# A change to a kernel

A Trainium2 kernel in raw Bass. Each change is traced through the code before it is run; then its result is given, and at the end why.

## The inputs

From the reference program:

~~~python
D_MODEL = 1024
BATCH = 1
SEQ = 512
DEPTH = 1
MIX_WIDTH = D_MODEL
HEAD_DIM = 64
ATT_WIDTH = MIX_WIDTH // 2
ATT_HEADS = ATT_WIDTH // HEAD_DIM
IDX_HEADS = 4
IDX_DIM = HEAD_DIM
TOPK_MAX = 256
Q_BLOCK = 128
ROPE_THETA = 10000.0
INDEXER_SCALE = (IDX_HEADS ** -0.5) * (IDX_DIM ** -0.5)
SSD_WIDTH = MIX_WIDTH - ATT_WIDTH
SSD_HEAD_DIM = 64
SSD_HEADS = SSD_WIDTH // SSD_HEAD_DIM
SSD_GROUPS = 2
D_STATE = 64
CONV_WIDTH = 4
CONV_CH = SSD_WIDTH + 2 * SSD_GROUPS * D_STATE
CHUNK = 128
N_GROUPS_MOE = 4
EXPERTS_PER_GROUP = 4
N_EXPERTS = N_GROUPS_MOE * EXPERTS_PER_GROUP
TOP_K_IN_GROUP = 2
EXPERT_FF = 256
ALPHA = (2 * DEPTH) ** 0.25
BETA = (8 * DEPTH) ** -0.25
LN_EPS = 1e-5
IN_SPLIT_SIZES = (ATT_WIDTH, HEAD_DIM, HEAD_DIM, IDX_HEADS * IDX_DIM, IDX_DIM, IDX_HEADS, SSD_WIDTH, CONV_CH, SSD_HEADS)
IN_WIDTH = sum(IN_SPLIT_SIZES)
IN_SPLIT_POINTS = tuple(int(v) for v in np.cumsum(IN_SPLIT_SIZES)[:-1])
DEPTH_2 = 2
MEM_LEN = 256
RNN_WIDTH = D_MODEL
def setup_inputs(seed=0):
    out = dict(first_inputs(seed))
    for name, value in second_inputs(seed + 1).items():
        if name != "x":
            out[name + "_2"] = value
    return out
def setup_inputs(seed=0):
    import zlib
    import numpy as np
    out = dict(_drawn_inputs(seed))
    spreads = {}
    factors = {'conv_b': 5.777,
     'b_route_group': 18.599,
     'b_route_expert': 8.0,
     'conv_b_2': 6.6,
     'b_rg_2': 200.0,
     'b_ig_2': 64.0,
     'sinks_2': 24.508}
    for name, (base, spread) in spreads.items():
        noise = np.random.default_rng([zlib.crc32(name.encode()), seed]).standard_normal(out[name].shape)
        drawn = base * np.exp(spread * noise) if base else spread * noise
        out[name] = jnp.asarray(drawn.astype(out[name].dtype))
    for name, factor in factors.items():
        out[name] = (out[name] * factor).astype(out[name].dtype)
    return out
~~~

## The kernel

This version passes the check below. Parts that the changes do not touch are left out, as marked.

~~~python
from collections import Counter
from contextlib import ExitStack
import numpy as np
import concourse.bass as bass
from concourse import mybir
ALU = mybir.AluOpType
ACT = mybir.ActivationFunctionType
F32 = mybir.dt.float32
F32R = mybir.dt.float32r
I32 = mybir.dt.int32
AX = mybir.AxisListType
P = 128
# ... lines 13 to 15 left out
KD = D // P
# ... lines 17 to 26 left out
LAYERS, MEM = 2, 256
# ... lines 28 to 31 left out
SLAB, RING = 1024, 3
TAIL = 3
# ... lines 34 to 37 left out
SLABS = L_BASE + LAYERS * N_LAYER
# ... lines 39 to 51 left out
PHASE_SEMS = (
    "params_landed",
# ... lines 54 to 56 left out
    "banks_read",
    "transposed",
    "hi_ready", "lo_ready",
    "chunk_ready",
    "small_products", "turned",
    "scores", "scores_read", "maxima",
    "probs",
    "sums_inverted", "divided", "divided_too",
# ... lines 65 to 71 stand in the diff
    "sp_in", "sp_exp", "sp_sum", "sp_log", "sp_done",
    "cumulated", "decay_in", "decays", "tokens_x",
    "cb_products", "decay_masked", "decay_exp", "decayed",
    "chunk_products", "state_ready",
    "gate_in", "gate_exp",
    "gates_full", "ups_full",
    "silu_done", "hidden", "hidden_hi", "hidden_lo",
    "first_half_summed",
# ... lines 80 to 121 left out
def build(nc, A, out):
    KB = 1024
    top = [(nc.sbuf_base + 63) // 64 * 64]
    def place(name, shape, dtype=F32, offset=None):
        size = 4 * int(np.prod(shape[1:]))
        if offset is None:
# ... lines 128 to 132 left out
    w_raw = place("w_raw", [P, RING, SLAB])
    w_hi = place("w_hi", [P, RING, SLAB], F32R)
    w_lo = place("w_lo", [P, RING, SLAB], F32R)
# ... lines 136 to 138 left out
    x_hi = place("x_hi", [P, KD, T], F32R)
    x_lo = place("x_lo", [P, KD, T], F32R)
# ... lines 141 to 144 left out
    gain_f = place("gain_f", [P, 2, KD])
# ... lines 146 to 159 left out
    vbuf = place("vbuf", [P, 2, T])
# ... lines 161 to 180 left out
    at = 0
# ... lines 182 to 185 left out
    ps = nc.alloc_psum_tensor("ps", [P, 8, 512], F32)
# ... lines 187 to 239 left out
    kvs = nc.dram_tensor("kvs", (LAYERS, KV_UNITS // LAYERS, P, T), F32, kind="Internal").ap()
# ... lines 241 to 312 left out
    with ExitStack() as ctx:
# ... lines 314 to 319 left out
        raw_landed = [sem(f"raw_landed{i}") for i in range(RING)]
        hi_done, lo_done, slab_used = sem("hi_done"), sem("lo_done"), sem("slab_used")
# ... lines 322 to 337 left out
            def at(self, more):
                return self.n + more
# ... lines 340 to 342 left out
            def at(self, name, more):
                return self.n[name] + more
            def passed(self, **counts):
                self.n.update(counts)
        NORM = dict(summed=NT, variance=NT, shift_ready=NT - 1, deviation=NT, normalised=NT - 1, last_normalised=1)
# ... lines 348 to 394 left out
        def _(sync):
            slab = Count()
            def load(src):
                slot = slab.n % RING
                if slab.n >= RING:
                    sync.wait_ge(lo_done, slab.at(1 - RING))
                k, n = src.shape[1], src.shape[2]
                sync.dma_start(w_raw[:, slot, :k * n].rearrange("p (k n) -> p k n", k=k), src)\
                    .then_inc(raw_landed[slot], 16)
# ... lines 404 to 410 left out
            for n, src in enumerate(slabs_first()):
                if n == N_IN - RING:
                    sync.dma_start(mt[:, :, :], A["mem_2"][0].rearrange("(t p) d -> p t d", p=P)).then_inc(mem_landed, 16)
                if n == N_IN + RING:
                    sync.wait_ge(slab_used, N_IN)
# ... lines 416 to 444 left out
            sync.wait_ge(slab_used, N_FIRST)
# ... lines 446 to 476 left out
            for l in range(LAYERS):
# ... lines 478 to 485 left out
        def _(pool):
            def low(slot, value):
                pool.wait_ge(hi_done, value)
                pool.tensor_tensor(w_lo[:, slot, :], w_raw[:, slot, :], w_hi[:, slot, :].bitcast(F32),
                                   ALU.subtract).then_inc(lo_done, 1)
# ... lines 491 to 494 left out
            for n in range(N_FIRST):
                low(n % RING, n + 1)
# ... lines 497 to 504 left out
            for n in range(N_FIRST, SLABS):
                low(n % RING, n + 1)
# ... lines 507 to 512 left out
        def _(pe):
# ... lines 514 to 517 left out
            def mm(o, a, b, first=True, last=True, inc=None):
                ins = pe.matmul(o, a, b, start=first, stop=last)
                if inc is not None:
                    assert not used_later[0]
                    ins.then_inc(s[inc], 1)
                elif used_later[0]:
                    ins.then_inc(slab_used, 1)
                    used_later[0] = False
                return ins
            def flip(o, a, inc=None):
                n = a.shape[0]
                ins = pe.transpose(o, a, ident[:n, :n])
                if inc is not None:
                    assert not used_later[0]
                    ins.then_inc(s[inc], 1)
                elif used_later[0]:
                    ins.then_inc(slab_used, 1)
                    used_later[0] = False
            def flush():
                if used_later[0]:
                    pe.drain().then_inc(slab_used, 1)
# ... lines 539 to 546 left out
            def take():
                pe.wait_ge(lo_done, slab.at(1))
                slab.n += 1
                return (slab.n - 1) % RING
            def three(o, ah, al, bh, bl, first, last, inc=None):
                mm(o, ah, bh, first, False)
                mm(o, al, bh, False, False)
                return mm(o, ah, bl, False, last, inc)
            def three_t(o, xh, xl, wh, wl, first, last, inc=None):
                mm(o, xh, wh, first, False)
                mm(o, xh, wl, False, False)
                return mm(o, xl, wh, False, last, inc)
            def pair_f(banks, xh, xl, width=256, nt=T, inc="products", follow=False, ready=None):
# ... lines 560 to 563 left out
                for h in range(2):
                    slot = take()
                    for c, kk in order:
                        m = (P, width - P)[c]
                        k, col, end = 4 * h + kk, kk * width + c * P, kk == 3
                        if follow and c == 0:
                            pe.wait_ge(s["lo_ready"], done.at("lo_ready", k + 1))
                        if ready is not None and c == 0:
                            ready(k)
                        ins = three(ps[:m, banks[c], 0:nt], w_hi[:, slot, col:col + m], w_lo[:, slot, col:col + m],
                                    xh[:, k, 0:nt], xl[:, k, 0:nt], k == 0, k == 7,
                                    inc if (h == 1 and end) else None)
                        if h == 0 and (c, kk) == order[-1]:
                            ins.then_inc(slab_used, 1)
                used_later[0] = True
            def rows_t(xh, xl, n, norm=True, tiles=(0, 1, 2, 3), ready=None):
                def part(t, k, slot, half):
# ... lines 581 to 584 left out
                    return three_t(ps[:, 2 * t + half, :], xh[:, k, tk], xl[:, k, tk], w_hi[:, slot, wk],
                                   w_lo[:, slot, wk], k == 0, k == n - 1, inc)
                def both(t, k, slot):
                    if ready is not None:
                        ready(k, t)
                    part(t, k, slot, 0)
                    return part(t, k, slot, 1)
                single = n - TAIL
                for k in range(single):
                    slot = take()
                    for t in tiles:
                        ins = both(t, k, slot)
                    ins.then_inc(slab_used, 1)
                a, b = take(), take()
                for t in (0, 1):
# ... lines 600 to 610 stand in the diff
                pe.drain().then_inc(slab_used, TAIL - 1)
            def narrow(bank, width, follow=False):
                slot = take()
                for k in range(KD):
                    col = k * width
                    if follow:
                        pe.wait_ge(s["lo_ready"], k + 1)
                    three(ps[:, bank, :], w_hi[:, slot, col:col + P], w_lo[:, slot, col:col + P], x_hi[:, k, :],
                          x_lo[:, k, :], k == 0, k == KD - 1, "narrow_products" if k == KD - 1 else None)
# ... lines 620 to 652 left out
            def to_features(src, tiles=NT, second=None):
                for k in range(KD):
                    if second is not None and k == KD // 2:
# ... lines 656 to 659 left out
            def normed_to_features(banks_in_use=True):
# ... lines 661 to 666 left out
                for t in range(NT - 1):
                    pe.wait_ge(s["normalised"], done.at("normalised", t + 1))
# ... lines 669 to 671 left out
                pe.wait_ge(s["last_normalised"], done.at("last_normalised", 1))
# ... lines 673 to 676 left out
            def attention(units, width, sc, pt, scores_of, values_of, by_head=False, beside=None):
                last = len(units) - 1
                def scores(u):
                    if u > last:
# ... lines 681 to 709 left out
                for u in range(last + 1):
                    transposes(u)
                    scores(u + 2)
                    if beside is not None:
                        beside(u)
                    if u >= 1:
                        values(u - 1)
                values(last)
# ... lines 718 to 720 left out
            pair_f((0, 1), x_hi, x_lo, follow=True)
            pair_f((2, 3), x_hi, x_lo)
            pair_f((4, 5), x_hi, x_lo)
# ... lines 724 to 749 left out
            pair_f((4, 5), x_hi, x_lo)
# ... lines 751 to 761 left out
            pair_f((0, 1), x_hi, x_lo)
# ... lines 763 to 767 left out
            pair_f((2, 3), x_hi, x_lo)
# ... lines 769 to 772 left out
            pair_f((0, 1), x_hi, x_lo)
# ... lines 774 to 777 left out
            for j in range(4):
                slot = take()
                for t in range(NT):
                    for kk in range(2):
                        k, tk, wk = 2 * j + kk, slice(t * P, t * P + P), slice(kk * 512, kk * 512 + 512)
                        ins = three_t(ps[:, Z_BANK[t], :], x_hi[:, k, tk], x_lo[:, k, tk], w_hi[:, slot, wk],
                                      w_lo[:, slot, wk], k == 0, k == 7, "products" if k == 7 else None)
                if j < 3:
                    ins.then_inc(slab_used, 1)
            pe.drain().then_inc(slab_used, 1)
# ... lines 788 to 794 left out
            beside = (f for f in range(8) for _ in kv_steps(f))
            def memory_beside(u):
                if u < 12:
                    if u and u % 3 == 0:
                        pe.wait_ge(kv_out, u // 3)
                    for _ in range(5 if u % 3 else 6):
                        next(beside)
# ... lines 802 to 806 left out
            attention(UNITS1, width1, sc1, pt1, scores1, lambda unit, h, j: vt1[:, j, :], by_head=True,
                      beside=memory_beside)
# ... lines 809 to 854 left out
            pe.wait_ge(s["lo_ready"], 1)
# ... lines 856 to 860 left out
            pe.wait_ge(s["hi_ready"], NT)
            for k in range(KD):
                pe.wait_ge(s["hi_ready"], k + 1)
# ... lines 864 to 964 left out
            for l in range(LAYERS):
# ... lines 966 to 977 left out
                pair_f((0, 1), x_hi, x_lo, follow=True)
                pair_f((2, 3), x_hi, x_lo)
# ... lines 980 to 985 left out
                pair_f((4, 5), x_hi, x_lo)
# ... lines 987 to 990 left out
                pair_f((0, 1), x_hi, x_lo)
# ... lines 992 to 995 left out
                pair_f((2, 3), x_hi, x_lo)
# ... lines 997 to 999 left out
                last = len(UNITS2) - 1
                def window_scores(u):
                    if u > last:
# ... lines 1003 to 1037 left out
                def gates_beside():
                    for n in range(KD):
                        c = n % 2
                        pe.wait_ge(s["evacuated"], done.at("evacuated", 9 + n))
                        for k in range(KD):
# ... lines 1043 to 1046 left out
                            slot, cols = slots[k // 4], slice((k % 4) * 256 + c * P, (k % 4) * 256 + c * P + P)
                            ins = three(ps[:, 2 + c, :], w_hi[:, slot, cols], w_lo[:, slot, cols], x_hi[:, k, :],
                                        x_lo[:, k, :], k == 0, k == KD - 1, "products" if k == KD - 1 else None)
                            if c == 1 and k == 3:
                                ins.then_inc(slab_used, 1)
# ... lines 1052 to 1054 left out
                beside = gates_beside()
                for u, steps in enumerate(FILL_FIRST):
                    window_scores(u)
                    for _ in range(steps):
                        next(beside)
                for u in range(last + 1):
# ... lines 1061 to 1065 left out
                    if u < last:
                        for _ in range(fill_steps(u)):
                            next(beside)
                    if u >= 1:
                        window_values(u - 1)
                window_values(last)
                for _ in beside:
# ... lines 1073 to 1075 left out
                for p in range(4):
                    name, count = (("scores_read", last + 1), ("evacuated", 18), ("probs_t_copied", last + 1),
# ... lines 1078 to 1080 left out
                done.passed(banks_read=11, turned=9, scores_read=last + 1, probs=2 * (last + 1), divided=last + 1, divided_too=last + 1,
                            probs_t_copied=last + 1, values_read=8, evacuated=18, lo_ready=KD)
                for p in range(4):
                    pe.wait_ge(s["gated"], done.at("gated", 2 * p + 2))
                    pair_f((2 * p, 2 * p + 1), x_hi, x_lo)
                pe.wait_ge(s["taps0"], done.at("taps0", 2))
                pair_f((0, 1), x_hi, x_lo)
                for g in range(2):
                    for h in range(2):
                        slot = take()
                        for q in range(4):
# ... lines 1092 to 1100 left out
                            for kk in range(2):
                                k, col = 4 * h + 2 * blk + kk, (2 * blk + kk) * 256 + c * P
                                if g == 0 and c == 0:
                                    pe.wait_ge(s["lo_ready"], done.at("lo_ready", k + 1))
                                three(ps[:, bank, :], w_hi[:, slot, col:col + P], w_lo[:, slot, col:col + P],
                                      yh[:, k, :], yl[:, k, :], kk == 0, kk == 1, "products" if kk == 1 else None)
                        used_later[0] = True
                done.passed(lo_ready=KD)
                for p in (1, 2, 3):
                    pe.wait_ge(s["i_done"], done.at("i_done", 2 * p))
                    pair_f(later_banks(p), x_hi, x_lo)
                for p in range(4):
                    name, count = ("i_done", 8) if p == 0 else ("gelu_done", 2 * p + 2)
                    pe.wait_ge(s[name], done.at(name, count))
                    pair_f(later_banks(p), x_hi, x_lo)
                def recurrent(k):
                    pe.wait_ge(s["lo_ready"], done.at("lo_ready", k + 1))
# ... lines 1118 to 1120 left out
                done.passed(gated=8, taps0=8, r_done=8, gelu_done=8, i_done=8, evacuated=8, lo_ready=KD)
                tiles = (1, 2, 3, 0)
                def merged_for(k, t):
                    if k == 0:
                        pe.wait_ge(s["branch_read"], done.at("branch_read", 2 * tiles.index(t) + 2))
                    if t in (0, tiles[0]):
                        pe.wait_ge(s["lo_ready"], done.at("lo_ready", k + 1))
                rows_t(mh, ml, KD, tiles=tiles, ready=merged_for)
                done.passed(branch_read=8, lo_ready=KD)
                normed_to_features()
                for p in range(4):
                    pair_f((2 * p, 2 * p + 1), x_hi, x_lo, follow=p == 0)
                done.passed(lo_ready=KD)
                def scores3(u, unit):
                    i, p = unit
                    if u == 0:
                        pe.wait_ge(s["params_landed"], done.at("params_landed", 16 * (6 + 4 + 3)))
# ... lines 1138 to 1154 left out
                def halves_of_tile(k, t):
                    if k == 0:
                        pe.wait_ge(s["lo_ready"], done.at("lo_ready", 2 * t + 2))
                rows_t(oh3, ol3, KD, ready=halves_of_tile)
                done.passed(lo_ready=KD)
                normed_to_features()
                pairs = 0
                for half, (c0, n) in enumerate(FF_HALVES):
                    for p in range(n // 2):
# ... lines 1164 to 1168 left out
                        pair_f((b, b + 1), x_hi, x_lo, inc="gates_full", follow=pairs == 0)
# ... lines 1170 to 1173 left out
                        pair_f((b + 2, b + 3), x_hi, x_lo, inc="ups_full")
# ... lines 1175 to 1182 left out
                done.passed(lo_ready=KD, first_half_summed=NT, silu_done=2 * pairs, hidden=2 * pairs, hidden_lo=2 * pairs,
                            params_landed=16 * (6 + 4 + 3 + 4 + 4))
                assert slab.n - n0 == N_LAYER, slab.n - n0
        @block.scalar
        def _(act):
            slab, phase, done = Count(), Count(), Tally()
            links = [0]
            def link(ins):
                links[0] += 1
                ins.then_inc(s["act_link"], 1)
                act.wait_ge(s["act_link"], links[0])
# ... lines 1194 to 1200 left out
            def split(count):
                for _ in range(count):
                    n = slab.n
                    act.wait_ge(raw_landed[n % RING], 16 * (n // RING + 1))
                    if n >= RING:
                        act.wait_ge(slab_used, slab.at(1 - RING))
                    act.activation(w_hi[:, n % RING, :], w_raw[:, n % RING, :], ACT.Copy).then_inc(hi_done, 1)
                    slab.n += 1
            def load(*pairs):
                for dst, src in pairs:
                    act.dma_start(dst, src).then_inc(s["params_landed"], 16)
            def high_parts(hi, nt=T, affine=None):
                for k in range(KD):
                    act.wait_ge(s["transposed"], done.at("transposed", k + 1))
                    if affine is None:
                        act.activation(hi[:, k, 0:nt], ps[:, k, 0:nt], ACT.Copy).then_inc(s["hi_ready"], 1)
                        continue
                    g, b = affine(k)
                    act.activation(hi[:, k, 0:nt], ps[:, k, 0:nt], ACT.Identity, scale=g, bias=b).then_inc(s["hi_ready"], 1)
                done.passed(transposed=KD)
            def attention(units, width, sc, pt, by_head=False):
# ... lines 1222 to 1231 left out
                for u, unit in enumerate(units):
# ... lines 1233 to 1237 left out
                    if by_head:
                        for h in range(2):
                            act.wait_ge(s["probs_t"], done.at("probs_t", 2 * u + h + 1))
                            act.activation(pt[:, u % 2, h, 0:w], transposed_bank(u, h, True)[:, 0:w], ACT.Copy)\
# ... lines 1242 to 1244 left out
                    else:
                        act.wait_ge(s["probs_t"], done.at("probs_t", u + 1))
                        src = ps[:, 4 + u % 2, :].rearrange("p (h n) -> p h n", h=2)
                        act.activation(pt[:, u % 2, :, 0:w], src[:, :, 0:w], ACT.Copy)\
# ... lines 1249 to 1254 left out
            def kv_store(u):
# ... lines 1256 to 1258 left out
                if u == 12:
                    act.wait_ge(kv_stored[11 % 4], 16 * (11 // 4 + 1))
                act.activation(kv_staged(u)[:, :], ps[:, KV_BANK[u], :], ACT.Copy).then_inc(kv_out, 1)
                act.wait_ge(kv_out, u + 1)
                act.dma_start(kvs[u // 8, u % 8], kv_staged(u)[:, :]).then_inc(kv_stored[u % 4], 16)
            def per_feature(name, l):
                return A[name + "_f"][l]
# ... lines 1266 to 1276 stand in the diff
                    act.wait_ge(s["variance"], done.at("variance", t + 1))
                    act.activation(dev[:, t:t + 1], mv[:, t, 1:2], ACT.Sqrt).then_inc(s["deviation"], 1)
                    if 1 <= t < NT - 1:
                        normalise(t - 1)
# ... lines 1281 to 1288 stand in the diff
                act.dma_start(res[:, :, 512 * h:512 * h + 512], x[:, :, 512 * h:512 * h + 512]).then_inc(x_landed[h], 16)
            split(2)
            high_parts(x_hi)
            split(RING - 2)
            act.dma_start(const[:, P:NCONST], A["tables"][:, P:NCONST]).then_inc(start, 16)
            def features(n, c, bank):
                act.wait_ge(s["products"], n)
                m = 68 if c == 7 else P
                act.activation(pf[:m, c, :], ps[:m, bank, :], ACT.Copy).then_inc(s["evacuated"], 1)
# ... lines 1298 to 1308 left out
            act.activation(iw[:, :, :], tw[:, :, 64:68], ACT.Copy, scale=IDX_SCALE).then_inc(s["evacuated"], 1)
# ... lines 1310 to 1327 left out
            act.activation(vt1[:, :, :], tv[:, :, HD:2 * HD], ACT.Copy).then_inc(s["evacuated"], 1)
# ... lines 1329 to 1332 left out
            act.activation(narrow_f[0:8, :], ps[0:8, 5, :], ACT.Copy).then_inc(s["narrow_copied"], 1)
# ... lines 1334 to 1338 left out
            act.activation(dt_raw[:, :].rearrange("p (t n) -> p t n", t=NT),
                           ps[:, 4, 0:P].rearrange("p (t n) -> p t n", t=NT)[:, :, 0:8], ACT.Copy)\
               .then_inc(s["narrow_copied"], 1)
            act.wait_ge(s["turned"], 8)
            for h in range(2):
                act.wait_ge(mem_turned, h + 1)
                act.activation(mem_t[h][:, :, :], ps[:, 4 * h:4 * h + 2, :].rearrange("p b (k n) -> p (b k) n", k=2), ACT.Copy)\
# ... lines 1346 to 1353 left out
            act.wait_ge(s["params_landed"], 16 * 6)
# ... lines 1355 to 1364 left out
            for c in range(4):
                act.wait_ge(s["transposed"], c + 1)
                act.activation(xt1[:, :, c * P:c * P + P], ps[:, c, :].rearrange("p (t n) -> p t n", t=NT),
                               ACT.Copy).then_inc(s["tokens_x"], 1)
            act.wait_ge(s["transposed"], 5)
            act.activation(bt1[:, :, :], ps[:, 4, :].rearrange("p (t n) -> p t n", t=NT), ACT.Copy)
# ... lines 1371 to 1387 left out
            act.activation(dev[:, :], mv[:, :, 0], ACT.Sqrt).then_inc(s["deviation"], 1)
            kv_store(8)
            barrier()
            high_parts(oh1, affine=lambda k: (1.0, 0.0) if k < 4 else (norm_w[:, k - 4:k - 3], 0.0))
# ... lines 1392 to 1397 left out
            normalise_tiles()
            act.wait_ge(s["params_landed"], 16 * 6)
            for k in range(KD):
                act.wait_ge(s["transposed"], k + 1)
                act.activation(xt[:, k, :], ps[:, k, :], ACT.Identity, scale=gain_f[:, 0, k:k + 1],
                               bias=gain_f[:, 1, k:k + 1]).then_inc(s["hi_ready"], 1)
            def pair_high(n):
# ... lines 1405 to 1407 left out
                act.activation(pair_h[:, n % SPLITS, :], pair_raw[n % RAWS][:, :], ACT.Copy).then_inc(pair_hi, 1)
            def block_high(b):
# ... lines 1410 to 1412 left out
                act.activation(xb_h[:, b % 2, :].rearrange("p (a n) -> p a n", a=2), ps[:, 5:7, :], ACT.Copy)\
                   .then_inc(s["block_hi"], 1)
            def block_store(b):
# ... lines 1416 to 1420 left out
                act.activation(yb[:, :].rearrange("p (a n) -> p a n", a=2), ps[:, 2:4, :], ACT.Copy)\
# ... lines 1422 to 1435 left out
            act.activation(xblk[:, 0, D:ROW], ps[:, 7, 0:PER_GROUP], ACT.Copy).then_inc(s["first_gates_copied"], 1)
            for step in range(1, UNITS + 1):
# ... lines 1438 to 1450 left out
                act.activation(eh[:, u % 2, :], ps[:, 4, 0:256], ACT.Copy).then_inc(s["hidden_h"], 1)
# ... lines 1452 to 1456 left out
            block_store(BLOCKS - 1)
            assert slab.n == L_BASE, slab.n
            load_norm("ln2_g", "ln2_b", 0)
            act.wait_ge(s["params_landed"], 16 * 10)
            barrier()
            kv_store(13)
            kv_store(14)
# ... lines 1464 to 1477 stand in the diff
                softplus(lam[:, 2, :], lam[:, 1, :], lam[:, 4, :], lam[:, 3, :])
                done.passed(sp_in=1, sp_sum=1)
                def product(j):
                    act.wait_ge(s["products"], done.at("products", j + 1))
                for j in range(10):
                    product(j)
                    dst = qf[:, j - 2, :] if j >= 2 else (kr[:, :] if j == 0 else vr[:, :])
                    act.activation(dst, ps[:, (j % 6), :], ACT.Copy).then_inc(s["evacuated"], 1)
# ... lines 1486 to 1489 left out
                for x in range(units + 4):
# ... lines 1491 to 1498 left out
                    if 0 <= u < units:
                        w = width2(UNITS2[u])
                        act.wait_ge(s["sums_inverted"], done.at("sums_inverted", u + 1))
                        act.activation(sc2[:, u % 4, 1, 0:w], sc2[:, u % 4, 1, 0:w], ACT.Copy,
                                       scale=rden[:, u % 4, 1:2]).then_inc(s["divided_too"], 1)
                    u = x - 2
                    if 0 <= u < units:
# ... lines 1506 to 1510 left out
                        act.activation(pt2[:, u % 2, :, 0:w], src[:, :, 0:w], ACT.Copy)\
                           .then_inc(s["probs_t_copied"], 1)
                    u = x - 4
                    if u >= 0 and u % NT == NT - 1:
                        p = u // NT
                        act.wait_ge(s["values"], done.at("values", u + 1))
                        act.activation(oh2[:, p, :], ps[:, 6 + p % 2, :], ACT.Copy).then_inc(s["hi_ready"], 1)
                    if x in GATE_AT:
                        n = GATE_AT.index(x)
                        product(n)
                        act.activation(mg[:, n, :], ps[:, 2 + n % 2, :], ACT.Copy).then_inc(s["evacuated"], 1)
# ... lines 1522 to 1530 left out
                def scanned_high(i):
                    act.wait_ge(s["convolved"], done.at("convolved", i + 1))
                    act.activation(yh[:, i, :], xc2[:, i, :], ACT.Copy).then_inc(s["hi_ready"], 1)
                for j in range(8):
# ... lines 1535 to 1539 left out
                    link(act.activation(t4[:, j % 4, :], ps[:, j, :], ACT.Copy))
# ... lines 1541 to 1564 left out
                for j in range(8):
# ... lines 1566 to 1568 left out
                    act.activation(vbuf[:, j % 2, :], ps[:, (4 + j) % 8, :], ACT.Sigmoid, bias=gate_bias[:, 1, j:j + 1])\
# ... lines 1570 to 1591 left out
                for p in range(4):
# ... lines 1593 to 1599 left out
                    if p < 2:
                        for j in range(4 * p, 4 * p + 4):
                            act.wait_ge(s["chunk_ready"], done.at("chunk_ready", j + 1))
                            act.activation(yh[:, j, :], xc2[:, j, :], ACT.Copy).then_inc(s["hi_ready"], 1)
                done.passed(products=8)
                for p in range(4):
                    split(2)
                    for j in (2 * p, 2 * p + 1):
                        act.wait_ge(s["merged"], done.at("merged", j + 1))
                        act.activation(mh[:, j, :], mg[:, j, :], ACT.Copy).then_inc(s["hi_ready"], 1)
                done.passed(products=8, convolved=8, i_used=8, tanh_done=8, mult2=8, chunk_ready=8, merged=8)
# ... lines 1611 to 1621 stand in the diff
                     *((vc[:, t, :].rearrange("p (u n) -> p u n", u=4),
                        kvs[l, 4:8].rearrange("u p (t n) -> t p u n", t=2)[t]) for t in range(2)))
                for j in range(8):
                    product(j)
                    act.activation(qc[:, j, :], ps[:, j, :], ACT.Copy).then_inc(s["evacuated"], 1)
                    if j % 2:
                        split(2)
                done.passed(products=8)
                landed(6 + 4 + 3)
                attention(UNITS3, width3, sc3, pt3)
                units = len(UNITS3)
                done.passed(maxima=units, values_read=units, values=units, probs_t=units)
                act.wait_ge(s["gain_used"], done.at("gain_used", 2))
# ... lines 1635 to 1645 stand in the diff
                        b = 4 * (pairs % 2)
                        for c in range(2):
                            act.wait_ge(s["gates_full"], done.at("gates_full", 2 * pairs + c + 1))
                            if pairs >= 2:
                                act.wait_ge(s["hidden"], done.at("hidden", 2 * (pairs - 2) + c + 1))
                            act.activation(fsg[:, pairs % 2, c, :], ps[:, b + c, :], ACT.Silu)\
                               .then_inc(s["silu_done"], 1)
                        split(2)
                        for c in range(2):
                            act.wait_ge(s["hidden"], done.at("hidden", 2 * pairs + c + 1))
                            act.activation(fh[:, 2 * p + c, :], fhd[:, c, :], ACT.Copy).then_inc(s["hidden_hi"], 1)
                        split(2)
                        pairs += 1
                    if half == 0:
                        act.wait_ge(s["gain_used"], done.at("gain_used", 3))
                        load_norm("ln3_g_2", "ln3_b_2", l)
                        split(n)
# ... lines 1663 to 1669 stand in the diff
        def _(dve):
            phase, done = Count(), Tally()
            links = [0]
            def link(ins):
                links[0] += 1
                ins.then_inc(s["dve_link"], 1)
                dve.wait_ge(s["dve_link"], links[0])
            def barrier():
# ... lines 1678 to 1686 left out
            def low_parts(hi, lo, source, nt=T):
                for k in range(KD):
                    dve.wait_ge(s["hi_ready"], done.at("hi_ready", k + 1))
                    dve.tensor_tensor(lo[:, k, 0:nt], source(k), hi[:, k, 0:nt].bitcast(F32), ALU.subtract)\
                       .then_inc(s["lo_ready"], 1)
                done.passed(hi_ready=KD)
            def low_of_scaled(hi, lo, gain_of):
                for k in range(KD):
                    dve.wait_ge(s["hi_ready"], done.at("hi_ready", k + 1))
# ... lines 1696 to 1709 stand in the diff
                return v.rearrange("p (h n) -> p h n", h=n)
            def wide(v, n):
                return v.unsqueeze(2).broadcast_to([v.shape[0], v.shape[1], n])
            def attention(units, width, sc, mask_of, scale, out_of, by_head=False, beside=None):
                def front(u):
                    unit = units[u]
                    w, high = width(unit), nmax[:, u % 4, :]
# ... lines 1717 to 1721 left out
                    if mask is None:
# ... lines 1723 to 1735 left out
                for u in range(len(units)):
# ... lines 1737 to 1739 left out
                    if beside is not None:
                        beside(u)
# ... lines 1742 to 1746 left out
            def softplus_end(x, e, u, log, tmp, to):
# ... lines 1748 to 1751 left out
                link(dve.tensor_tensor(tmp, e, tmp, ALU.subtract))
# ... lines 1753 to 1758 left out
            def layer_norm(alpha, in_banks=True, add=None, last=False):
# ... lines 1760 to 1765 left out
                def first(t):
                    if in_banks:
                        dve.wait_ge(s["products"], done.at("products", t + 1))
                        y = res[:, t, :].rearrange("p (a b) -> p a b", a=2)
                        dve.scalar_tensor_tensor(y, y, alpha, ps[:, 2 * t:2 * t + 2, :], ALU.mult, ALU.add)\
                           .then_inc(s["summed"], 1)
                    else:
                        add(t)
                    dve.wait_ge(s["summed"], done.at("summed", t + 1))
                    statistics(t, 0)
                    link(statistics(t, 1))
                    spread(t)
# ... lines 1778 to 1783 left out
                def second(t):
                    dve.wait_ge(s["deviation"], done.at("deviation", t + 1))
# ... lines 1786 to 1788 left out
                first(0)
                first(1)
                second(0)
                first(2)
# ... lines 1793 to 1798 left out
                else:
                    first(end)
                    second(2)
                if last:
                    return
                dve.wait_ge(s["deviation"], done.at("deviation", NT))
                link(dve.reciprocal(rdev[:, end:NT], dev[:, end:NT]))
                dve.tensor_scalar(res[:, end, :], res[:, end, :], mv[:, end, 0:1], rdev[:, end:NT],
                                  ALU.subtract, ALU.mult).then_inc(s["last_normalised"], 1)
# ... lines 1808 to 1810 left out
            def residual_gain():
# ... lines 1812 to 1816 left out
                ins.then_inc(s["gain_used"], 1)
                dve.wait_ge(s["gain_used"], done.at("gain_used", 1))
                done.passed(gain_used=1)
            dve.memset(gain[:, :, :], 0.0).then_inc(blanked, 1)
            low_parts(x_hi, x_lo, from_banks())
# ... lines 1822 to 1887 left out
            attention(UNITS1, width1, sc1, lambda unit: mb[:, unit[0], 0:width1(unit)], HD ** -0.5,
                      lambda unit: heads(ot1[:, unit[0], P * unit[1]:P * unit[1] + P], 2), by_head=True,
                      beside=choose_beside)
# ... lines 1891 to 1912 left out
            dve.tensor_tensor(dec[:, 3, :], dec[:, 2, :], dec[:, 0, :], ALU.subtract).then_inc(s["decay_in"], 1)
# ... lines 1914 to 1960 left out
            dve.wait_ge(s["deviation"], 1)
# ... lines 1962 to 1969 left out
            dve.wait_ge(s["hi_ready"], 1)
# ... lines 1971 to 1991 left out
            dve.tensor_tensor(g_exp, g_log, one4(g_max, 4), ALU.subtract).then_inc(s["gate_in"], 1)
# ... lines 1993 to 2009 left out
            link(dve.tensor_tensor(spill[:, 4, :], upto, spare, ALU.subtract))
# ... lines 2011 to 2024 left out
            def pair_low(n):
                dve.wait_ge(pair_hi, n + 1)
                dve.tensor_tensor(pair_l[:, n % SPLITS, :], pair_raw[n % RAWS][:, :], pair_h[:, n % SPLITS, :].bitcast(F32),
                                  ALU.subtract).then_inc(pair_lo, 1)
            def block_low(b):
                dve.wait_ge(s["block_hi"], b + 1)
                dve.tensor_tensor(xb_l[:, b % 2, :].rearrange("p (a n) -> p a n", a=2), ps[:, 5:7, :],
                                  xb_h[:, b % 2, :].bitcast(F32).rearrange("p (a n) -> p a n", a=2), ALU.subtract)\
# ... lines 2033 to 2044 left out
            dve.tensor_tensor(e12, m2, m1, ALU.subtract).then_inc(s["gate_in"], 1)
# ... lines 2046 to 2066 left out
            for step in range(1, UNITS + 1):
# ... lines 2068 to 2078 left out
                dve.tensor_tensor(el[:, u % 2, :], ps[:, 4, 0:256], eh[:, u % 2, :].bitcast(F32), ALU.subtract)\
                   .then_inc(s["hidden_l"], 1)
                if step + 1 < UNITS:
                    pair_low(pair_of(step + 1, 0))
                    pair_low(pair_of(step + 1, 1))
            barrier()
            def add_experts(t):
                dve.wait_ge(gathered, 16 * NT)
                dve.scalar_tensor_tensor(res[:, t, :], res[:, t, :], ALPHA1, ysum[:, t, :], ALU.mult, ALU.add)\
# ... lines 2088 to 2094 stand in the diff
                softplus_end(lam[:, 0, :], lam[:, 2, :], lam[:, 3, :], lam[:, 4, :], lam[:, 5, :], lam[:, 6, :])
                link(dve.tensor_scalar(lam[:, 7, :], lam[:, 6, :], -8.0, None, ALU.mult))
                link(dve.tensor_scalar(lam[:, 6, :], lam[:, 6, :], 8.0, None, ALU.mult))
                done.passed(sp_exp=1, sp_log=1, sp_sum=1)
                turned = [0]
                def turn(n, bank, raw, dst):
                    dve.wait_ge(s["small_products"], done.at("small_products", n))
                    dve.tensor_tensor(vbuf[:, 0, :], ps[:, bank, :], consts["sin2"], ALU.mult)\
                       .then_inc(s["banks_read"], 1)
                    link(dve.tensor_tensor(vbuf[:, 1, :], raw, consts["cos2"], ALU.mult))
                    dve.wait_ge(s["banks_read"], done.at("banks_read", n))
                    dve.tensor_tensor(dst, vbuf[:, 0, :], vbuf[:, 1, :], ALU.add).then_inc(s["turned"], 1)
# ... lines 2107 to 2145 left out
                def low_part(p):
                    dve.wait_ge(s["hi_ready"], done.at("hi_ready", p + 1))
                    dve.tensor_tensor(ol2[:, p, :], ps[:, 6 + p % 2, :], oh2[:, p, :].bitcast(F32), ALU.subtract)\
# ... lines 2149 to 2159 left out
                done.passed(small_products=11, banks_read=11, turned=9, scores=n, probs_t=n, scores_read=n, probs=2 * n,
                            sums_inverted=n, hi_ready=8, values=n, products=10 + 8)
# ... lines 2162 to 2179 left out
                for j in range(8):
                    dve.wait_ge(s["i_done"], done.at("i_done", j + 1))
                    dve.tensor_tensor(xc2[:, j, :], xc2[:, j, :], vbuf[:, j % 2, :], ALU.mult).then_inc(s["i_used"], 1)
                dve.wait_ge(s["i_used"], done.at("i_used", 8))
                for j in range(8):
# ... lines 2185 to 2188 left out
                    link(dve.tensor_tensor(vbuf[:, j % 2, :], ga[:, j, :], ga[:, j, :], ALU.mult))
                    dve.scalar_tensor_tensor(t8[:, j, :], vbuf[:, j % 2, :], 1.0, t8[:, j, :], ALU.add, ALU.mult)\
# ... lines 2191 to 2200 left out
                for j in range(8):
                    dve.wait_ge(s["evacuated"], done.at("evacuated", 18 + j + 1))
                    product(j)
                    dve.tensor_tensor(vbuf[:, j % 2, :], rnn_gate(j), ps[:, (j + 2) % 8, :], ALU.mult)\
                       .then_inc(s["branch_read"], 1)
                    dve.wait_ge(s["branch_read"], done.at("branch_read", j + 1))
                    dve.tensor_tensor(mg[:, j, :], mg[:, j, :], vbuf[:, j % 2, :], ALU.add).then_inc(s["merged"], 1)
                    if j % 2:
                        for i in (j - 1, j):
                            dve.wait_ge(s["hi_ready"], done.at("hi_ready", i + 1))
                            dve.tensor_tensor(ml[:, i, :], mg[:, i, :], mh[:, i, :].bitcast(F32), ALU.subtract)\
                               .then_inc(s["lo_ready"], 1)
# ... lines 2213 to 2227 stand in the diff
                    for p in range(n // 2):
                        b = 4 * (pairs % 2)
                        for c in range(2):
                            j = 2 * pairs + c
                            dve.wait_ge(s["silu_done"], done.at("silu_done", j + 1))
                            dve.wait_ge(s["ups_full"], done.at("ups_full", j + 1))
                            if pairs >= 1:
# ... lines 2235 to 2238 left out
                        for c in range(2):
                            j, chunk = 2 * pairs + c, 2 * p + c
                            dve.wait_ge(s["hidden_hi"], done.at("hidden_hi", j + 1))
                            dve.tensor_tensor(fl[:, chunk, :], fhd[:, c, :], fh[:, chunk, :].bitcast(F32), ALU.subtract)\
# ... lines 2243 to 2251 left out
                done.passed(silu_done=2 * pairs, ups_full=2 * pairs, hidden_hi=2 * pairs, hidden_lo=2 * pairs,
                            params_landed=16 * (6 + 4 + 3 + 4 + 4))
                dve.wait_ge(s["first_half_summed"], NT * (l + 1))
                layer_norm(1.0, last=l == LAYERS - 1)
            t = NT - 1
            link(dve.scalar_tensor_tensor(res[:, t, :], res[:, t, :], mv[:, t, 0:1], gain[:, 0, :], ALU.subtract, ALU.mult))
            dve.wait_ge(s["deviation"], done.at("deviation", NT))
# ... lines 2259 to 2291 left out
~~~

## The check

Each version is built for the chip and then run in the instruction-level simulator with its race detector on. The run must end, and the outputs must be finite and agree with the reference within bounds. A version can fail by a data race, a semaphore race, a deadlock, NaN or inf, wrong values, a read of memory that it has not written, or a refusal by the build. The simulator fills memory that was never written with NaN and refuses most reads of bytes that still belong to an earlier tile.

## Change 1, to the kernel above

~~~diff
--- before.py
+++ after.py
@@ -65,7 +65,7 @@
     "probs_t", "probs_t_copied",
     "values", "values_read",
     "last_half", "half_summed", "summed", "variance", "shift_ready",
-    "deviation", "normalised", "last_normalised", "gain_used",
+    "deviation", "normalised", "last_normalised", "gain_used", "scaled",
     "relu", "relu_used",
     "narrow_products", "narrow_copied",
     "taps0", "convolved", "activated",
@@ -600,11 +600,12 @@
                     both(t, single, a)
                     both(t, single + 1, b)
                 c = take()
-                for t in (0, 1):
-                    both(t, single + 2, c)
-                for k, slot in ((single, a), (single + 1, b), (single + 2, c)):
+                both(2, single, a)
+                both(0, single + 2, c)
+                both(3, single, a).then_inc(slab_used, 1)
+                both(1, single + 2, c)
+                for k, slot in ((single + 1, b), (single + 2, c)):
                     both(2, k, slot)
-                both(3, single, a).then_inc(slab_used, 1)
                 for half in range(2):
                     part(3, single + 1, b, half)
                     part(3, single + 2, c, half)
@@ -1266,11 +1267,13 @@
             def load_norm(g, b, l):
                 load((gain[:, 0, :], A[g][l].partition_broadcast(P)), (gain[:, 1, :], A[b][l].partition_broadcast(P)),
                      (gain_f[:, 0, :], per_feature(g, l)), (gain_f[:, 1, :], per_feature(b, l)))
-            def normalise_tiles(beside=None, last=False):
+            def normalise_tiles(first=None, beside=None, last=False):
                 def normalise(t):
                     act.wait_ge(s["shift_ready"], done.at("shift_ready", t + 1))
                     act.activation(res[:, t, :], res[:, t, :], ACT.Identity, scale=rdev[:, t:t + 1],
                                    bias=shift[:, t:t + 1]).then_inc(out_normalised if last else s["normalised"], 1)
+                if first is not None:
+                    first()
                 for t in range(NT):
                     if t == NT - 1:
                         normalise(t - 1)
@@ -1281,8 +1284,13 @@
                     if t == 1 and beside is not None:
                         beside()
                 done.passed(**NORM)
-            def norm_high_parts():
-                high_parts(x_hi, affine=lambda k: (gain_f[:, 0, k:k + 1], gain_f[:, 1, k:k + 1]))
+            def norm_high_parts(splits):
+                for k in range(KD):
+                    act.wait_ge(s["scaled"], done.at("scaled", k + 1))
+                    act.activation(x_hi[:, k, :], ps[:, k, :], ACT.Copy).then_inc(s["hi_ready"], 1)
+                    if splits and k in (1, 4):
+                        split(1)
+                done.passed(transposed=KD, scaled=KD)
             act.dma_start(const[:, 0:P], A["tables"][:, 0:P]).then_inc(first_landed, 16)
             x = A["x"][0].rearrange("(t p) d -> p t d", p=P)
             for h in range(2):
@@ -1464,14 +1472,15 @@
             normalise_tiles(beside=lambda: kv_store(15))
             for l in range(LAYERS):
                 end = L_BASE + (l + 1) * N_LAYER
-                split(RING if l == 0 else RING - 1)
+                if l == 0:
+                    split(RING)
+                norm_high_parts(splits=l > 0)
                 load((taps[:, :, :], per_feature("conv_w_2", l)),
                      (tap_bias[:, :], per_feature("conv_b_2", l)),
                      (gate_bias[:, 0, :], per_feature("b_rg_2", l)),
                      (gate_bias[:, 1, :], per_feature("b_ig_2", l)),
                      (lam[:, 0, :], per_feature("lru_lambda_2", l)),
                      (sink[:, :], A["sinks_2"][l].partition_broadcast(P)))
-                norm_high_parts()
                 def landed(n):
                     act.wait_ge(s["params_landed"], done.at("params_landed", 16 * n))
                 landed(6)
@@ -1611,11 +1620,10 @@
                 act.wait_ge(s["gain_used"], done.at("gain_used", 1))
                 load_norm("ln1_g_2", "ln1_b_2", l)
                 split(KD - TAIL)
-                normalise_tiles(beside=lambda: split(1))
+                normalise_tiles(first=lambda: split(1))
                 done.passed(products=NT)
                 landed(6 + 4)
-                split(TAIL - 1)
-                norm_high_parts()
+                norm_high_parts(splits=True)
                 for i in range(4):
                     act.wait_ge(kv_stored[i], 4 * KV_UNITS)
                 load((kc[:, :, :].rearrange("p (u c) n -> p u (c n)", c=2), kvs[l, 0:4].rearrange("u p n -> p u n")),
@@ -1635,11 +1643,10 @@
                 load_norm("ln2_g_2", "ln2_b_2", l)
                 high_parts(oh3)
                 split(KD - TAIL)
-                normalise_tiles(beside=lambda: split(1))
+                normalise_tiles(first=lambda: split(1))
                 done.passed(products=NT)
                 landed(6 + 4 + 3 + 4)
-                split(TAIL - 1)
-                norm_high_parts()
+                norm_high_parts(splits=True)
                 pairs = 0
                 for half, (c0, n) in enumerate(FF_HALVES):
                     for p in range(n // 2):
@@ -1663,7 +1670,7 @@
                 landed(6 + 4 + 3 + 4 + 4)
                 split(FF_HALVES[1][1] - TAIL)
                 assert slab.n == end
-                normalise_tiles(beside=(lambda: split(1)) if l < LAYERS - 1 else None, last=l == LAYERS - 1)
+                normalise_tiles(first=(lambda: split(1)) if l < LAYERS - 1 else None, last=l == LAYERS - 1)
                 done.passed(products=2 * NT, evacuated=18 + 8 + 8, gain_used=3, gates_full=2 * pairs, hidden=2 * pairs,
                             params_landed=16 * (6 + 4 + 3 + 4 + 4))
         @block.vector
@@ -1696,14 +1703,20 @@
                     dve.scalar_tensor_tensor(lo[:, k, :], ps[:, k, :], gain_of(k), hi[:, k, :].bitcast(F32), ALU.mult,
                                              ALU.subtract).then_inc(s["lo_ready"], 1)
                 done.passed(hi_ready=KD)
-            def low_of_normed():
+            def low_of_normed(landed):
+                def low(k):
+                    dve.wait_ge(s["hi_ready"], done.at("hi_ready", k + 1))
+                    dve.tensor_tensor(x_lo[:, k, :], ps[:, k, :], x_hi[:, k, :].bitcast(F32), ALU.subtract)\
+                       .then_inc(s["lo_ready"], 1)
+                dve.wait_ge(s["params_landed"], done.at("params_landed", 16 * landed))
                 for k in range(KD):
-                    dve.wait_ge(s["hi_ready"], done.at("hi_ready", k + 1))
-                    link(dve.scalar_tensor_tensor(vbuf[:, k % 2, :], ps[:, k, :], gain_f[:, 0, k:k + 1],
-                                                  x_hi[:, k, :].bitcast(F32), ALU.mult, ALU.subtract))
-                    dve.tensor_scalar(x_lo[:, k, :], vbuf[:, k % 2, :], gain_f[:, 1, k:k + 1], None, ALU.add)\
-                       .then_inc(s["lo_ready"], 1)
-                done.passed(hi_ready=KD)
+                    dve.wait_ge(s["transposed"], done.at("transposed", k + 1))
+                    dve.tensor_scalar(ps[:, k, :], ps[:, k, :], gain_f[:, 0, k:k + 1], gain_f[:, 1, k:k + 1], ALU.mult,
+                                      ALU.add).then_inc(s["scaled"], 1)
+                    if k >= 1:
+                        low(k - 1)
+                low(KD - 1)
+                done.passed(hi_ready=KD, transposed=KD)
             def from_banks(nt=T):
                 return lambda k: ps[:, k, 0:nt]
             def heads(v, n):
@@ -2088,7 +2101,7 @@
                    .then_inc(s["summed"], 1)
             layer_norm(1.0, in_banks=False, add=add_experts)
             for l in range(LAYERS):
-                low_of_normed()
+                low_of_normed(0)
                 dve.wait_ge(s["params_landed"], done.at("params_landed", 16 * 6))
                 link(dve.tensor_scalar(lam[:, 0, :], lam[:, 0, :], -1.0, None, ALU.mult))
                 softplus_start(lam[:, 0, :], lam[:, 1, :])
@@ -2213,15 +2226,16 @@
                 done.passed(taps0=8, i_done=8, i_used=8, tanh_done=8, decay_done=8, mult2=8, mult=8, gelu_done=8,
                             chunk_ready=8, evacuated=18 + 8 + 8, branch_read=8, hi_ready=8, products=8)
                 layer_norm(ALPHA2)
-                low_of_normed()
+                low_of_normed(6 + 4)
                 residual_gain()
                 attention(UNITS3, width3, sc3, lambda unit: None, 256 ** -0.5,
                           lambda unit: heads(ot3[:, unit[0], 512 * unit[1]:512 * unit[1] + 512], 2))
                 n = len(UNITS3)
                 done.passed(scores=n, scores_read=n, probs=2 * n, probs_t=n, values=n, products=8)
                 low_parts(oh3, ol3, from_banks())
+                done.passed(transposed=KD)
                 layer_norm(ALPHA2)
-                low_of_normed()
+                low_of_normed(6 + 4 + 3 + 4)
                 residual_gain()
                 pairs = 0
                 for half, (c0, n) in enumerate(FF_HALVES):
~~~

### Trace

1. Hunks in order.
- `PHASE_SEMS`: gains `scaled`.
- PE `rows_t` tail: reorders the matmuls on slabs a, b, c; `slab_used` for a fires earlier.
- ScalarE `normalise_tiles`: new `first` callback, run before the tile loop.
- ScalarE `norm_high_parts`: waits `scaled` in place of `transposed`, uses a plain Copy from `ps[:, k, :]` to `x_hi`, and may run `split(1)` at k = 1 and 4.
- Layer start: `split(RING)` only at l = 0; the six loads come after `norm_high_parts`.
- Two middle places and the layer end: `beside` becomes `first`; `split(TAIL - 1)` moves into `norm_high_parts`.
- VectorE `low_of_normed(landed)`: waits `params_landed` and `transposed`, scales bank k in place, increments `scaled`, and computes the low part one step behind; `vbuf` is dropped.
- Call sites: 0, 6+4, 6+4+3+4, and `done.passed(transposed=KD)` after `low_parts(oh3, ...)`.

2. PE tail, n = 8, single = 5. The loop does tiles 0 and 1 on a (k=5) and b (k=6). Then come tile 2 on a, tile 0 on c (k=7), tile 3 on a with `slab_used`, tile 1 on c, tile 2 on b and c, and tile 3 on b and c. Every tile still sees k = 5, 6, 7 once, with `stop` at 7. Tiles finish in the order 0, 1, 2, 3, so VectorE's `products` count `t + 1` still means tile t. Is a read after its release? Its reads are tiles 0, 1, 2 and 3; tile 3 is last and carries the increment. The Trainium skill's TensorE page says matmuls complete in program order, so the release covers all four. The drain adds `TAIL - 1` = 2 for b and c.

3. The `ready` hooks under the new order. `merged_for` waits `lo_ready` for t in (0, 1). Tile 2 at k=5 follows tile 0 at k=5, which waited for 6. Tile 1 at k=7 follows tile 0 at k=7, which waited for 8. `halves_of_tile` acts only at k == 0, outside the tail. Nothing is read early.

4. Slab counts on ScalarE. Let r be the first slab of a `rows_t`; ScalarE is RING = 3 ahead, so `split(KD - TAIL)` ends with r+7 done. `first` then splits r+8, which needs `slab_used` ≥ r+6: five singles plus a. Inside `norm_high_parts`, r+9 (k=1) and r+10 (k=4) need r+7 and r+8, which the drain gives. Total 5+1+2 = 8, as before. At the layer end `assert slab.n == end` precedes `first`; for l = 0 that makes end+1, and the next layer's `splits=True` makes end+3, equal to the old 1 + (RING - 1). In the last layer `first` is None, so no slab beyond the end is asked for.

5. Can `split(1)` in `first` block a cycle? It waits for PE to reach tile 3 on a. Up to there PE needs `lo_done` through slab c (r+7, already split by ScalarE, with the low part from GpSimd) and the low parts of `mh`/`oh3`, whose high parts ScalarE issued before `split(KD - TAIL)`. PE waits for no `normalised` inside `rows_t`. VectorE may sit in `first(t)` waiting for `products`, which PE supplies regardless. Sync's load of r+8 waits `lo_done` ≥ r+6, already reachable. No cycle shows.

6. Splits inside the high-part loop: ScalarE pauses after `hi_ready` k=1 for `slab_used` r+7. PE drained `rows_t` before `normed_to_features`, so that value comes before any `transposed` of this round. VectorE meanwhile waits `hi_ready` 3 in `low(2)`, which only delays it. r+10 needs raw slot reuse at `lo_done` ≥ r+8, meaning r+7's low part. That too is independent of later ScalarE work.

7. Bank ordering. For k=0 VectorE waits `transposed` 1, writes bank 0, and increments `scaled` to 1. ScalarE waits `scaled` 1, reads bank 0, and gives `hi_ready` 1. VectorE writes bank 1 meanwhile; the PSUM page forbids two engines on one bank and quadrant, and these are different banks. `low(0)` waits `hi_ready` 1 and then reads bank 0, after ScalarE finished. At k=4, VectorE writes bank 4 while ScalarE may read bank 3, and `low(3)` waits `hi_ready` 4. At the end `low(7)` waits `hi_ready` 8.

8. Is VectorE's own write then read of bank k ordered? The VectorE page says program order does not make a read-after-write safe. Here `scaled` fires on completion of the write, ScalarE waits on it, and `low(k)` waits `hi_ready` k+1: a semaphore chain closes it.

9. PE refilling banks: `pair_f(..., follow=True)` waits `lo_ready` k+1 before c == 0, and `lo_ready` 1 follows `low(0)`, the last access of bank 0. The c = 1 sequence depends on `order`, in left-out lines. Bank 1's last access still precedes `lo_ready` 2, which was also the point where its old reader had finished. Later pairs run after all eight. VectorE writes leave the written-bits alone, and the new groups begin with `start=True`.

10. Tallies for `transposed` on VectorE. Per layer the printed ScalarE code counts three `norm_high_parts` and one `high_parts(oh3)`, 32 in all. VectorE now passes 8 + 8 + 8 (oh3) + 8 = 32. Layer 1 therefore starts from 32 on both. `scaled` is 24 per layer on both sides. The barrier's reset is in left-out lines, but raw waits such as `transposed`, `c + 1` after earlier use imply it, for VectorE's `hi_ready` as well.

11. Parameters. For l = 0, ScalarE waits `16 * 10` and then runs `barrier()`, so `gain_f` has landed; the wait with 0 adds nothing. Middle calls need 160 and 272. The loads issued by then are 6+4 = 10 and 6+4+3+4 = 17, exactly, because the `kc`/`vc` and ln3 loads come after `norm_high_parts`. For l = 1, 0 over a base of 336 is all 21 loads; the next six are now issued after `norm_high_parts`, so they cannot fill the count. VectorE's later wait for `16 * 6` follows its `low(7)`, whose `hi_ready` 8 ScalarE gives before issuing the loads: no cycle.

12. Overwrite of `gain_f`: each next `load_norm` follows a `norm_high_parts` that waited for all `scaled`, hence after VectorE's reads. Overwrite of `vbuf`: the dropped links leave `turn` as its next writer. Earlier reads of `vbuf` end in `merged`, which ScalarE waits on before `hi_ready`, which VectorE then waits on.

13. Operands: `tensor_scalar` has one PSUM input, an fp32 PSUM output, and two fp32 [P,1] SBUF scalars; the PSUM page allows 4-byte VectorE writes. `tensor_tensor` has one PSUM input and one SBUF input. ScalarE Copy into F32R matches `high_parts`. The value is gain·x + bias, and the low part is that minus its rounded high part, so the numbers keep their meaning. `normalise_tiles` callers all use keywords.

14. Weighing: no fault found. The riskiest new access is the in-place write of `ps[:, k, :]`, opened by the `transposed` wait and closed for its readers by `scaled` and `hi_ready`. Residual doubt lies in left-out lines (`order`, the barrier, Sync waits, the semaphore total). The forecast is a pass.

Verdict before the run: it passes the check (chance of passing: 86 in 100).

### Result

The version passed the check. It also gave the right result on a Trainium2 chip.

## Why change 1 passed

A near version failed with a data race:

~~~text
RaceCondition: Single-core race (core 0)
READ(gain_f_57) without proper synchronization with prior op WRITE(gain_f_57) that updates params_landed to 144, but this READ only waited on params_landed >= 96 since its last clear or decrement (256 increments before that are not counted). The prior op is SDMA packets on HWDGE queue of Activation (qActDynamicHW) engines 0,1,2,3,4,5,6,7,8,9,10,11,12,13,14,15 (#51 on engine 0).
[cut]
~~~

From that version to this one:

~~~diff
--- before.py
+++ after.py
@@ -1704,9 +1704,10 @@
                                              ALU.subtract).then_inc(s["lo_ready"], 1)
                 done.passed(hi_ready=KD)
-            def low_of_normed():
+            def low_of_normed(landed):
                 def low(k):
                     dve.wait_ge(s["hi_ready"], done.at("hi_ready", k + 1))
                     dve.tensor_tensor(x_lo[:, k, :], ps[:, k, :], x_hi[:, k, :].bitcast(F32), ALU.subtract)\
                        .then_inc(s["lo_ready"], 1)
+                dve.wait_ge(s["params_landed"], done.at("params_landed", 16 * landed))
                 for k in range(KD):
                     dve.wait_ge(s["transposed"], done.at("transposed", k + 1))
@@ -2101,5 +2102,5 @@
             layer_norm(1.0, in_banks=False, add=add_experts)
             for l in range(LAYERS):
-                low_of_normed()
+                low_of_normed(0)
                 dve.wait_ge(s["params_landed"], done.at("params_landed", 16 * 6))
                 link(dve.tensor_scalar(lam[:, 0, :], lam[:, 0, :], -1.0, None, ALU.mult))
@@ -2226,5 +2227,5 @@
                             chunk_ready=8, evacuated=18 + 8 + 8, branch_read=8, hi_ready=8, products=8)
                 layer_norm(ALPHA2)
-                low_of_normed()
+                low_of_normed(6 + 4)
                 residual_gain()
                 attention(UNITS3, width3, sc3, lambda unit: None, 256 ** -0.5,
@@ -2235,5 +2236,5 @@
                 done.passed(transposed=KD)
                 layer_norm(ALPHA2)
-                low_of_normed()
+                low_of_normed(6 + 4 + 3 + 4)
                 residual_gain()
                 pairs = 0
~~~

The easiest place to break was the first read of `gain_f`. Before the change VectorE read it after `hi_ready`, and ScalarE had issued that activation only after `landed(6 + 4)`; the chain carried the landing of the parameters. Now VectorE reads `gain_f[:, 0, k:k + 1]` after `transposed`, which does not carry ScalarE's `landed(6 + 4)`, so it can be ahead of that wait.

The line that keeps it right is `dve.wait_ge(s["params_landed"], done.at("params_landed", 16 * landed))`. Without it the near version raced: the message names a write of `gain_f` that brings `params_landed` to 144, and a reader that waited only for 96. 96 is VectorE's own `16 * 6`. 144 is the ninth load: six at the layer start, then two `gain` loads, then `gain_f[:, 0, :]`. So the pair is likely the `ln1_g_2` load of layer 0 against the call now written `low_of_normed(6 + 4)`, which waits for 160. The 256 uncounted increments fit `16 * 6` plus `16 * 10`, cleared earlier.

The call with 0 needs nothing more: at layer 0 the parameters landed before `barrier()`, and at layer 1 the base covers 336, all 21 loads, with the next six issued after `norm_high_parts`.

The rule is the code's and the message's: an ordered wait for the DMA's full count, the reader's own or one received through a chain, covers the read.

The trace in hindsight. The forecast was right. Step 11 decided it: 160 and 272 cover exactly the 10 and 17 loads issued by then, and the wait with 0 is safe at both layers. Its counts recompute.

Step 13 is false where it says "callers all use keywords": one printed call is bare, `normalise_tiles()`. It does no harm, since no caller passes positionally.

Step 10 inferred the reset by the barrier, step 9 left `order` open, and step 4 took the end of the layer's last product loop from left-out lines. The pass settles these for the check; the chip run gave the right result too. The final step ranked the in-place bank write as the riskiest access, while the near version failed on the parameters, which step 11 had closed.

To carry over. When a change moves the first read of a DMA-loaded operand to another engine, check that the new reader itself waits for that load's count, or receives it through a chain that still precedes the read.
